# A change to a kernel

A Trainium2 kernel in raw Bass for eight cores. Each change is traced through the code before it is run; then its result is given, and at the end why.

## The inputs

From the reference program:

~~~python
D_MODEL = 1024
BATCH = 8
SEQ = 4096
DEPTH = 1
N_META = 16
BLOCK = 128
WINDOW = 128
HEAD_DIM = 64
A_HEADS = D_MODEL // 256
A_V_DIM = 2 * HEAD_DIM
A_WIDTH = A_HEADS * A_V_DIM
B_HEADS = D_MODEL // 128
B_KV_HEADS = max(1, B_HEADS // 4)
B_GROUP = B_HEADS // B_KV_HEADS
B_WIDTH = B_HEADS * HEAD_DIM
D_FF = -(-8 * D_MODEL // (3 * 256)) * 256
EPS = 1e-6
QA_W = A_HEADS * 2 * HEAD_DIM
KA_W = A_HEADS * 2 * HEAD_DIM
VA_W = A_WIDTH
QB_W = B_WIDTH
KB_W = B_KV_HEADS * HEAD_DIM
VB_W = B_KV_HEADS * HEAD_DIM
GATE_W = D_MODEL
PROJ_W = QA_W + KA_W + VA_W + QB_W + KB_W + VB_W + 2 * GATE_W
def setup_inputs(seed: int = 0) -> dict:
    key = jax.random.key(seed)
    ks = jax.random.split(key, 20)
    def w(k, shape, fan_in):
        return jax.random.normal(k, shape, jnp.float32) * (fan_in ** -0.5)
    def gain(k, shape):
        return 1.0 + 0.02 * jax.random.normal(k, shape, jnp.float32)
    return {
        "x": jax.random.normal(ks[0], (BATCH, SEQ, D_MODEL), jnp.float32),
        "meta_tokens": jax.random.normal(ks[1], (N_META, D_MODEL), jnp.float32),
        "norm_mix": gain(ks[2], (DEPTH, D_MODEL)),
        "w_in": w(ks[3], (DEPTH, D_MODEL, PROJ_W), D_MODEL),
        "lambda_q1": 0.1 * jax.random.normal(ks[4], (DEPTH, HEAD_DIM), jnp.float32),
        "lambda_k1": 0.1 * jax.random.normal(ks[5], (DEPTH, HEAD_DIM), jnp.float32),
        "lambda_q2": 0.1 * jax.random.normal(ks[6], (DEPTH, HEAD_DIM), jnp.float32),
        "lambda_k2": 0.1 * jax.random.normal(ks[7], (DEPTH, HEAD_DIM), jnp.float32),
        "subln_gain": gain(ks[8], (DEPTH, A_V_DIM)),
        "sink_logits": 0.5 * jax.random.normal(ks[9], (DEPTH, B_HEADS), jnp.float32),
        "w_branch_a": w(ks[10], (DEPTH, A_WIDTH, D_MODEL), A_WIDTH),
        "w_branch_b": w(ks[11], (DEPTH, B_WIDTH, D_MODEL), B_WIDTH),
        "w_out": w(ks[12], (DEPTH, D_MODEL, D_MODEL), D_MODEL),
        "norm_ffn": gain(ks[13], (DEPTH, D_MODEL)),
        "w_ff_gate": w(ks[14], (DEPTH, D_MODEL, D_FF), D_MODEL),
        "w_ff_up": w(ks[15], (DEPTH, D_MODEL, D_FF), D_MODEL),
        "w_ff_down": w(ks[16], (DEPTH, D_FF, D_MODEL), D_FF),
        "norm_final": gain(ks[17], (D_MODEL,)),
    }
~~~

## The kernel

This version passes the check below. Parts that the changes do not touch are left out, as marked.

~~~python
import numpy as np
import ml_dtypes
import concourse.bass as bass
import concourse.mybir as mybir
from concourse.bass_utils import run_bass_kernel_spmd
F32 = mybir.dt.float32
BF16 = mybir.dt.bfloat16
AF = mybir.ActivationFunctionType
ALU = mybir.AluOpType
AX = mybir.AxisListType
D = 1024
SEQ = 4096
NMETA = 16
L = SEQ + NMETA
DFF = 2816
PROJ_W = 4352
EPS = 1e-6
LAMBDA_INIT = 0.8 - 0.6 * 1.0
SLOPE_A = [2.0 ** (-2.0 * (i + 1)) for i in range(4)]
SLOPE_B = [2.0 ** (-1.0 * (i + 1)) for i in range(8)]
NEG = -8.0 * 30000.0 * 16.0
THR = 60.0
HEADS = (3, 2, 1, 0)
NW = 9
UNITS = 42
SBUF_LO, SBUF_HI = 16512, 229344
class Arena:
    def __init__(self, nc, base, limit):
        self.nc = nc
        self.off = base
        self.limit = limit
        self.n = 0
    def alloc(self, name, shape, dt):
        nbytes = int(np.prod(shape[1:])) * (2 if dt == BF16 else 4)
        o = (self.off + 63) // 64 * 64
        assert o + nbytes <= self.limit, (name, o, nbytes, self.limit)
        self.off = o + nbytes
        self.n += 1
        return self.nc.alloc_sbuf_tensor_at(f"{name}_{self.n}", list(shape), dt, offset=o)
def make_consts():
    kl = np.arange(128, dtype=np.float64)[:, None]
    cst = np.zeros((128, 288), np.float64)
# ... lines 43 to 63 left out
def first_order():
    jobs, order = [], []
    def job(kind, t, i, on):
        jobs.append(dict(j=len(jobs), kind=kind, t=t, i=i, on=on))
        order.append(("job", jobs[-1]))
# ... lines 69 to 93 left out
    count = {"a": 0, "v": 0}
# ... lines 95 to 101 left out
    for T in range(8):
# ... lines 103 to 130 left out
def kv_range(T, h):
    slope = SLOPE_A[h]
    blocks = ([j for j in range(0, 4 * T) if slope * (128.0 * (4 * T - j - 1) + 1.0) < THR] + list(range(4 * T, 4 * T + 4))
              + [j for j in range(4 * T + 4, 32) if slope * (128.0 * (j - 4 * T - 4) + 1.0) < THR])
    return min(blocks), max(blocks) + 1
# ... lines 136 to 145 left out
        for br in range(2):
            yield "Y", T, f, br
    for blk in range(4):
        for half in range(2):
# ... lines 150 to 159 left out
    for half in range(2):
        for blk in range(4):
            for k in range(6):
                yield "dn", T, half, blk, k
def ring_job(step):
    k = step[0]
    if k == "G":
        return step[:4], step[4] == 0, step[4] == 1
    if k == "W":
        return step[:4], step[4] == 0, step[4] == 1
    if k == "gu":
        return step[:4], step[4] == 0, step[4] == 1
    if k == "dn":
        return step[:4], step[4] == 0, step[4] == 5
    if k in ("Y", "tr", "yt", "bt"):
        return step, True, True
    return None, False, False
class Order:
    def __init__(self, tiles):
        self.tiles = tiles
        self.steps = []
        self.at = dict(pe=0.0, act=0.0, dve=0.0, pool=0.0)
        self.ready = {("q", 0): 20.0}
        self.bank = [0.0, 0.0]
        self.jobs = 0
        self.of = {}
        self.later = []
        self.done = set()
    def run(self, engine, need, cost):
        t = max([self.at[engine]] + [self.ready.get(n, 0.0) for n in need]) + cost
        self.at[engine] = t
        return t
    def claim(self, name):
        self.of[name] = self.jobs % 2
        self.jobs += 1
    def emit(self, st):
        self.steps.append(st)
        self.done.add(st if st[0] not in "sv" else (st[0], st[1]["n"]))
        k, rd = st[0], self.ready
        if k == "s":
            it = st[1]
            n = it["n"]
            rd["s"] = self.run("pe", [("half", n - 1)], 0.84 if it.get("ty", -1) >= 0 else 0.41) + 0.15
            for half in range(2):
                if it["bias"]:
                    rd["b"] = self.run("dve", ["s"], 0.7) + 0.1
                rd["p", n] = self.run("act", ["b" if it["bias"] else "s", ("pv", n - 2)], 0.6) + 0.12
                if half == 0:
                    rd["half", n] = rd["p", n]
        elif k == "v":
            it = st[1]
            n = it["n"]
            rd["pv", n] = self.run("pe", [("p", n)] + ([("g", it["grp"] - 1)] if it["first"] else []), 0.455) + 0.15
            if it["last"] and it["br"] == "A":
                rd["g", it["grp"]] = self.run("dve", [("pv", n)] + (["accfree"] if it["first_group"] else []),
                                              1.4 if it["gname"] == "diag" else 1.85) + 0.1
                if it["last_group"]:
                    self.later += [("fin", it["T"], it["h"], kk) for kk in range(5)] + [("yt", it["T"], it["h"])]
            elif it["last"]:
                rd["g", it["grp"]] = rd["bt", it["i"]] = self.run("dve", [("pv", n)], 1.4) + 0.1
                self.later.append(("bt", it["T"], it["i"]))
# ... lines 221 to 285 left out
        k, rd = st[0], self.ready
# ... lines 287 to 312 left out
    def needs(self, st):
        k = st[0]
        if k == "yt":
            return [("yt", st[1], st[2])]
        if k == "bt":
            return [("bt", st[2])]
        if k == "Y":
            return [("sg", st[1], st[2])]
        if k == "W":
            return [("m", st[1]), ("x", st[1], st[2])]
        if k == "tr":
            return [("hs", st[1], st[2])]
        if k == "gu" and st[2:] == (0, 0, 0):
            return [("mT", st[1])]
        if k == "dn" and st[2] == 0 and st[3] == 0:
            return [("hid", st[1])]
        return []
# ... lines 330 to 339 left out
            if it["tile_start"] and it["T"] == 1:
# ... lines 341 to 345 left out
        elif k in ("yt", "bt"):
# ... lines 347 to 355 left out
        elif k == "tr":
            return ("rs", st[1], st[2]) in done
        elif k == "sq":
            return st[1] == 0 or ("fsq", st[1] - 1, 3) in done
        elif k == "rs":
            m = st[1] * 4 + st[2]
            return m < 2 or ("tr", (m - 2) // 4, (m - 2) % 4) in done
        return True
    def when(self, st):
        k, rd = st[0], self.ready
        if k == "s":
            it = st[1]
            need = [("half", it["n"] - 1)] + ([("q", it["T"])] if it["tile_start"] else [])
        elif k == "v":
            it = st[1]
            need = [("p", it["n"])] + ([("g", it["grp"] - 1)] if it["first"] else [])
        elif k == "fin":
            need = [(None, ("rr", st[1], st[2]), None, ("sq", st[1], st[2]), ("ss", st[1], st[2]))[st[3]]]
        elif k == "sq":
            need = [("W", st[1], st[2])]
        elif k == "fsq":
            need = [("dn", st[1], st[2])]
        elif k in ("rs", "fo", "lx"):
            need = [st]
        else:
            name, first, last = ring_job(st)
            need = self.needs(st)
            if first:
                rd["bank"] = self.bank[self.jobs % 2]
                need = need + ["bank"]
        return max([0.0] + [rd.get(n, 0.0) for n in need])
    def build(self):
        att = []
        items = [it for tile in self.tiles for it in tile]
        for it in items:
            att.append(("s", it))
            if it["n"] > 0:
                att.append(("v", items[it["n"] - 1]))
        att.append(("v", items[-1]))
        fill = [st for T in range(-1, 8) for st in fill_steps(T)]
        weight = [0.0]
        for k, it in att:
# ... lines 398 to 400 left out
        for i, (k, it) in enumerate(att):
            T = it["T"]
# ... lines 403 to 405 left out
        for T in range(-1, 8):
# ... lines 407 to 460 left out
    jobs = {}
# ... lines 462 to 484 left out
def build_nc():
    nc = bass.Bass("TRN2", target_bir_lowering=False)
    def din(name, shape, dt=F32):
        return nc.dram_tensor(name, list(shape), dt, kind="ExternalInput").ap()
# ... lines 489 to 507 left out
    out = nc.dram_tensor("out", [SEQ, D], F32, kind="ExternalOutput").ap()
    w_scr = nc.dram_tensor("w_scr", [UNITS, 128, 2048], BF16, kind="Internal").ap()
    k_scr = nc.dram_tensor("k_scr", [4, 128, 4096], BF16, kind="Internal").ap()
    v_scr = nc.dram_tensor("v_scr", [4, 128, 32, 129], BF16, kind="Internal").ap()
    qa_scr = nc.dram_tensor("qa_scr", [8, 128, 4, 512], BF16, kind="Internal").ap()
    qb_scr = nc.dram_tensor("qb_scr", [8, 128, 4, 512], BF16, kind="Internal").ap()
    g_scr = nc.dram_tensor("g_scr", [64, 128, 2, 512], F32, kind="Internal").ap()
    PSF = nc.alloc_psum_tensor("psf", [128, 8 * 512], F32)
    PS3 = PSF.ap().rearrange("p (b n) -> p b n", n=512)
    def bank(i):
        return PS3[:, i, :]
    def bankb(i):
        return PSF.ap()[:, i * 512:(i + 1) * 512].bitcast(BF16)
    A = Arena(nc, SBUF_LO, SBUF_HI)
    ident = A.alloc("ident", [128, 128], BF16)
    cst = A.alloc("cst", [128, 288], F32)
# ... lines 524 to 538 left out
    KV_K = [A.alloc("kvk", [128, 4096], BF16) for _ in range(2)]
    KV_V = [A.alloc("kvv", [128, 32, 129], BF16) for _ in range(2)]
# ... lines 541 to 543 left out
    Pt = [A.alloc("Pt", [128, 2, 512], BF16) for _ in range(2)]
    wtab = A.alloc("wtab", [128, 896], F32)
    bwt = A.alloc("bwt", [128, 3, 2, 512], BF16)
# ... lines 547 to 570 left out
    G = Arena(nc, area_g, SBUF_HI)
# ... lines 572 to 575 left out
    B = Arena(nc, area_g, SBUF_HI)
# ... lines 577 to 588 left out
    H = Arena(nc, hid_at, B.off)
# ... lines 590 to 592 left out
    QT = [QT0, QT1]
# ... lines 594 to 596 left out
    def sem(name):
        return nc.alloc_semaphore(name)
# ... lines 599 to 605 left out
    t_first, a_first, v_first = sem("t_first"), sem("a_first"), sem("v_first")
    d_kst, d_vst, d_qst, d_scr = sem("d_kst"), sem("d_vst"), [sem("d_qst0"), sem("d_qst1")], [sem(f"d_scr{i}") for i in range(4)]
    d_tab, d_q, d_kv = sem("d_tab"), [sem("d_q0"), sem("d_q1")], [sem("d_kv0"), sem("d_kv1")]
    t_s, v_b, a_p, t_pv, v_g = sem("t_s"), sem("v_b"), sem("a_p"), sem("t_pv"), sem("v_g")
    v_y = sem("v_y")
    t_job, a_free, v_free = sem("t_job"), sem("a_free"), sem("v_free")
# ... lines 612 to 615 left out
    jobs1, order1, count1 = first_order()
    NJ1 = len(jobs1)
    tiles = attention_items()
    steps = Order(tiles).build()
    ring, ring_no = ring_tables(steps)
    NCONST = 9
    GLAST = ring["G", 7, 7, 1]["j"]
    first_b = min(it["grp"] for it in tiles[0] if it["br"] == "B")
    def block_rows(kb):
        return 16 if kb == 0 else 128
    def oreg(s, qb):
        ri = qb * 2 + s
        return 3 + ri // 3, (ri % 3) * 129, ri
    def sbank(n, half):
        return (2 * n + half) % 3
    def rbank(name):
        return 6 + ring[name]["j"] % 2
    def freed(name):
        return ring[name]["free"][1]
    def gate_slot(T, f):
        if f in (0, 7):
            return 0, 2 * T + (1 if f == 0 else 2)
        return f, T + 1
    def unit(T, kind, *a):
        if kind == "Y":
            f, br = a
            return T * UNITS + (f // 4) * 2 + br
        if kind == "W":
            half, part = a
            return T * UNITS + 4 + half * 2 + part
        if kind == "gu":
            f, sel = a
            return T * UNITS + 8 + f // 2 * 2 + sel
        half, k = a
        return T * UNITS + 30 + half * 6 + k
    def scr_group(u):
        return 0 if u < 8 else 1 if u < 18 else 2 if u < 30 else 3
    SCR_ALL = (8, 10, 12, 12)
    def units_done(st):
        if st[0] == "Y" and st[2] in (3, 7):
            return [unit(st[1], "Y", st[2], st[3])]
        if st[0] == "W" and st[2] == 3 and st[4] == 1:
            return [unit(st[1], "W", st[3], 0), unit(st[1], "W", st[3], 1)]
        if st[0] == "gu" and st[2] % 2 == 1 and st[4] == 1:
            return [unit(st[1], "gu", st[2], st[3])]
        if st[0] == "dn" and st[3] == 3:
            return [unit(st[1], "dn", st[2], st[4])]
        return []
    def program_tensor(pe):
        pe.wait_ge(d_id, 32)
        seen = set()
        for what, arg in order1:
# ... lines 668 to 695 left out
            if jb["j"] >= 6:
                back = jobs1[jb["j"] - 6]
                if back["on"] == "a":
                    pe.wait_ge(a_first, back["done"])
                else:
                    pe.wait_ge(v_first, back["done"])
            for c in range(8):
                if kind == "K":
# ... lines 704 to 724 left out
                    ins = pe.matmul(bank(b)[:16, 0:128], lhsT=Zm[:, c, :], rhs=Wkvb[:, c, 128:256],
                                    start=(c == 0), stop=(c == 7))
                elif kind == "Q":
                    ins = pe.matmul(bank(b), lhsT=Wq[:, c, i * 128:(i + 1) * 128], rhs=Zt[t][:, c, :],
                                    start=(c == 0), stop=(c == 7))
                else:
                    ins = pe.matmul(bank(b), lhsT=Wqb[:, c, i * 128:(i + 1) * 128], rhs=Zt[t][:, c, :],
                                    start=(c == 0), stop=(c == 7))
            ins.then_inc(t_first, 1)
        pe.wait_ge(d_wg, 64)
        def claim(name):
            j = ring[name]["j"]
            if j >= 2:
                on, count = ring_no[j - 2]["free"]
                if on == "a":
                    pe.wait_ge(a_free, count)
                else:
                    pe.wait_ge(v_free, count)
        def weights(u):
            pe.wait_ge(d_w[u % NW], 16 * (u // NW + 1))
            return Wr[u % NW]
        for st in steps:
            k = st[0]
            if k == "s":
                it = st[1]
                n, T, rows, blk = it["n"], it["T"], it["rows"], it["blk"]
                if n == 0:
                    pe.wait_ge(a_first, count1["a"])
                    pe.wait_ge(v_first, count1["v"])
                if it["br"] == "B" and it["grp"] == first_b:
                    pe.wait_ge(d_tab, 32)
                if it["tile_start"]:
                    pe.wait_ge(d_q[T % 2], 32 * (T // 2 + 1))
                if it["head_start"]:
                    pe.wait_ge(d_kv[it["kv"] % 2], 32 * (it["kv"] // 2 + 1))
                if n > 0:
                    pe.wait_ge(a_p, 2 * n - 1)
                if it["br"] == "A":
                    kt = Kmeta[:, it["h"], :] if blk < 0 else KV_K[it["kv"] % 2][:, blk * 128:(blk + 1) * 128]
                    for s in range(2):
                        ins = pe.matmul(PS3[:rows, sbank(n, s), :], lhsT=kt[s * 64:(s + 1) * 64, :],
                                        rhs=QT[T % 2][s * 64:(s + 1) * 64, it["h"], :], start=True, stop=True)
                else:
                    c0 = 0 if blk < 0 else 16 + 128 * blk
                    q0 = (it["i"] % 4) * 128
                    if blk >= 0:
                        for g in range(2):
                            pe.matmul(PS3[:, sbank(n, g), :], lhsT=ident[:, :], rhs=bwt[:, it["ty"], g, :],
                                      start=True, stop=False, skip_group_check=True)
                    for g in range(2):
                        ins = pe.matmul(PS3[:rows, sbank(n, g), :].rearrange("p (r q) -> p r q", q=128),
                                        lhsT=KTb[g * 64:(g + 1) * 64, c0:c0 + rows],
                                        rhs=QTb[T % 2][g * 64:(g + 1) * 64, :, q0:q0 + 128], start=(blk < 0), stop=True,
                                        skip_group_check=True)
                ins.then_inc(t_s, 1)
            elif k == "v":
                it = st[1]
                n, rows, blk = it["n"], it["rows"], it["blk"]
                pe.wait_ge(a_p, 2 * n + 2)
                if it["first"] and it["grp"] > 0:
                    pe.wait_ge(v_g, it["grp"])
                if it["br"] == "A":
                    va = Vmeta[:rows, it["h"], :] if blk < 0 else KV_V[it["kv"] % 2][:, blk, :]
                    for qb in range(4):
                        for s in range(2):
                            ob, oo, ri = oreg(s, qb)
                            ins = pe.matmul(PS3[:, ob, oo:oo + 129], lhsT=Pt[n % 2][:rows, s, qb * 128:(qb + 1) * 128],
                                            rhs=va, start=(it["first"] and ri % 3 == 0), stop=it["last"],
                                            skip_group_check=True)
                else:
                    for g in range(2):
                        for r in range(4):
                            ins = pe.matmul(PS3[:, 3 + g, r * 65:(r + 1) * 65],
                                            lhsT=Pt[n % 2][:rows, g, r * 128:(r + 1) * 128], rhs=Vb[:rows, blk + 1, g, :],
                                            start=(it["first"] and r == 0), stop=it["last"], skip_group_check=True)
                ins.then_inc(t_pv, 1)
            elif k == "yt":
                T, h = st[1:]
                claim(st)
                pe.wait_ge(v_y, T * 4 + HEADS.index(h) + 1)
                for qb in range(4):
                    ins = pe.transpose(out=bankb(rbank(st))[:, qb * 128:(qb + 1) * 128], in_=ybf4[:, qb, :],
                                       identity=ident[:, :])
                ins.then_inc(t_job, 1)
            elif k == "bt":
# ... lines 810 to 888 left out
    def program_scalar(act):
        def square_in(kb):
            rows = block_rows(kb)
            act.wait_ge(d_xt[kb % 4], 16 * (kb // 4 + 1))
            if kb > 0:
                act.wait_ge(a_sq, kb)
            act.activation(out=junk[:rows, :], in_=xt[kb % 4][:rows, :], func=AF.Square, scale=1.0 / 32.0,
                           accum_out=stt[:rows, kb % 4, 0:1]).then_inc(a_sq, 1)
        square_in(0)
        square_in(1)
        for what, arg in order1:
            if what == "turn":
                if arg + 2 < 33:
                    square_in(arg + 2)
                if arg == 20:
                    act.wait_ge(d_const, 16 * NCONST)
                    act.activation(out=esink[:], in_=esink[:], func=AF.Exp).then_inc(a_lam, 1)
                    act.wait_ge(v_lam, 2)
                    act.activation(out=lams[:, 2:4], in_=lams[:, 0:2], func=AF.Exp).then_inc(a_lam, 1)
                continue
            jb = arg
# ... lines 910 to 913 left out
            if kind == "Q":
                if i == 0 and t > 0:
                    act.wait_ge(d_qst[0], 16 * t)
                act.activation(out=qst[0][:, i, :], in_=bank(b), func=AF.Copy).then_inc(a_first, 1)
            elif kind == "QB":
                if i == 0 and t > 0:
                    act.wait_ge(d_qst[1], 16 * t)
                act.activation(out=qst[1][:, i, :], in_=bank(b), func=AF.Copy).then_inc(a_first, 1)
            elif kind == "VB":
                act.activation(out=Vb[:, 1 + 4 * t + i, :, 0:64], in_=bank(b)[:, 0:128].rearrange("p (g d) -> p g d", d=64),
                               func=AF.Copy).then_inc(a_first, 1)
            elif kind == "Km":
                act.activation(out=Kmeta[:, i, :], in_=bank(b)[:, 0:16], func=AF.Copy).then_inc(a_first, 1)
            else:
                act.activation(out=KTb[:, 0:16], in_=bank(b)[:, 0:16], func=AF.Copy).then_inc(a_first, 1)
        for st in steps:
            k = st[0]
            if k == "s":
                it = st[1]
                n, rows, T, blk = it["n"], it["rows"], it["T"], it["blk"]
                if n >= 2:
                    act.wait_ge(t_pv, n - 1)
                for half in range(2):
                    if it["bias"]:
                        act.wait_ge(v_b, 2 * it["nb"] + half + 1)
                    elif half == 0:
                        act.wait_ge(t_s, n + 1)
                    if it["br"] == "A" and it["gname"] != "diag":
                        h = it["h"]
                        col = h * 32 + (4 * T - blk) if it["gname"] == "below" else 128 + h * 32 + (blk - 4 * T - 4)
                        act.activation(out=Pt[n % 2][:, half, :], in_=PS3[:, sbank(n, half), :], func=AF.Exp, scale=0.125,
                                       bias=cst[:, col:col + 1]).then_inc(a_p, 1)
                    else:
                        act.activation(out=Pt[n % 2][:rows, half, :], in_=PS3[:rows, sbank(n, half), :], func=AF.Exp,
                                       scale=0.125).then_inc(a_p, 1)
            elif k == "G" and st[4] == 1:
                t, f, br, part = st[1:]
                q = t * 8 + f
                act.wait_ge(t_job, ring[st[:4]]["j"] + 1)
                g = 2 * q + br
                if g >= 4:
                    act.wait_ge(d_gst[g % 4], 16 * (g // 4))
                act.activation(out=gst[g % 4][:, :], in_=bank(rbank(st[:4])), func=AF.Tanh, scale=0.5).then_inc(a_free, 1)
            elif k == "sq":
                T, blk = st[1:]
                m = T * 4 + blk
                act.wait_ge(v_free, freed(("W", T, blk, 1)))
# ... lines 961 to 967 left out
            elif k == "gu" and st[3] == 0 and st[4] == 1:
                T, f = st[1:3]
                act.wait_ge(t_job, ring[st[:4]]["j"] + 1)
                if T * 22 + f >= 2:
                    pT, pf = divmod(T * 22 + f - 2, 22)
                    act.wait_ge(v_free, freed(("gu", pT, pf, 1)))
                act.activation(out=tg[f % 2][:, :], in_=bank(rbank(st[:4])), func=AF.Tanh, scale=0.5).then_inc(a_tg, 1)
            elif k == "fsq":
                T, blk = st[1:]
# ... lines 977 to 983 left out
    def program_vector(ve):
        nch = [0]
        def chain(ins):
            ins.then_inc(v_chain, 1)
            nch[0] += 1
        ve.wait_ge(d_id, 32)
        def norm_in(kb):
            rows = block_rows(kb)
            ve.wait_ge(p_rs, kb + 1)
            if kb >= 2:
                ve.wait_ge(t_tr, kb - 1)
            ve.tensor_scalar(out=xs[kb % 2][:rows, :], in0=xt[kb % 4][:rows, :], scalar1=stt[:rows, 4 + kb % 4, 0:1],
                             scalar2=None, op0=ALU.mult).then_inc(v_xs, 1)
        norm_in(0)
        ve.wait_ge(p_ones, 3)
        for what, arg in order1:
            if what == "turn":
# ... lines 1001 to 1007 left out
                ve.tensor_tensor(out=zt, in0=pv[:, :, 0:rows],
                                 in1=gmix[:, :].unsqueeze(2).broadcast_to([128, 8, rows]), op=ALU.mult).then_inc(v_zh, 1)
                if kb == 20:
                    ve.wait_ge(d_const, 16 * NCONST)
# ... lines 1012 to 1015 left out
                    for i in range(2):
                        ve.wait_ge(v_chain, 2 + i)
                        ve.tensor_reduce(out=lams[:, i:i + 1], in_=lamj[:, i, :], axis=AX.X, op=ALU.add).then_inc(v_lam, 1)
                    ve.wait_ge(a_lam, 2)
                    chain(ve.tensor_tensor(out=lams[:, 5:6], in0=lams[:, 3:4], in1=lams[:, 2:3], op=ALU.subtract))
# ... lines 1021 to 1028 left out
            if kind == "K":
                if i == 0 and t > 0:
                    ve.wait_ge(d_kst, 16 * t)
                ve.tensor_copy(out=kst[:, i, :], in_=bank(b)).then_inc(v_first, 1)
            elif kind == "KB":
                ve.tensor_copy(out=KTb[:, 16 + 512 * t:16 + 512 * (t + 1)], in_=bank(b)).then_inc(v_first, 1)
            elif kind == "V":
                if i == 0 and t > 0:
                    ve.wait_ge(d_vst, 16 * t)
                ve.tensor_copy(out=vst[:, :, i, 0:128], in_=bank(b).rearrange("p (h n) -> p h n", n=128)).then_inc(v_first, 1)
            elif kind == "Vm":
                ve.tensor_copy(out=Vmeta[:16, :, 0:128],
                               in_=bank(b)[:16, :].rearrange("p (h n) -> p h n", n=128)).then_inc(v_first, 1)
            else:
                ve.tensor_copy(out=Vb[:16, 0, :, 0:64],
                               in_=bank(b)[:16, 0:128].rearrange("p (g d) -> p g d", d=64)).then_inc(v_first, 1)
        ve.wait_ge(d_tab, 32)
        flat = acc[:].rearrange("p r c -> p (r c)")
        for st in steps:
            k = st[0]
            if k == "s" and st[1]["bias"]:
                it = st[1]
                ve.wait_ge(t_s, it["n"] + 1)
                for s in range(2):
                    sb = PS3[:, sbank(it["n"], s), :]
                    off = 384 - 128 * (it["blk"] - 4 * it["T"])
                    ve.scalar_tensor_tensor(out=sb, in0=wtab[:, off:off + 512], scalar=-8.0 * SLOPE_A[it["h"]],
                                            in1=sb, op0=ALU.mult, op1=ALU.add).then_inc(v_b, 1)
            elif k == "v" and st[1]["last"] and st[1]["br"] == "A":
                it = st[1]
                gname, h = it["gname"], it["h"]
                ve.wait_ge(t_pv, it["n"] + 1)
                if it["grp"] > 0:
                    ve.wait_ge(v_g, it["grp"])
                hn = it["T"] * 4 + HEADS.index(h)
                if it["first_group"] and hn > 0:
                    ve.wait_ge(p_acc, hn)
                    ve.wait_ge(v_rr, hn)
                if gname == "diag":
                    pieces = [(3, 0, 0, 387, 0), (4, 0, 3, 387, 0), (5, 0, 6, 258, 0)]
                else:
                    pieces = [(3, 0, 0, 258, 0), (3, 258, 2, 129, 1), (4, 0, 3, 129, 1), (4, 129, 4, 258, 2), (5, 0, 6, 258, 3)]
                base = 256 if gname == "below" else 272
                for ob, oo, ri, w, qb in pieces:
                    cap = cst[:, base + h * 4 + qb:base + h * 4 + qb + 1]
                    src = PS3[:, ob, oo:oo + w]
                    dst = flat[:, ri * 129:ri * 129 + w]
                    if it["first_group"] and gname == "diag":
                        ins = ve.tensor_copy(out=dst, in_=src)
                    elif it["first_group"]:
                        ins = ve.tensor_scalar(out=dst, in0=src, scalar1=cap, scalar2=None, op0=ALU.mult)
                    elif gname == "diag":
                        ins = ve.tensor_tensor(out=dst, in0=src, in1=dst, op=ALU.add)
                    else:
                        ins = ve.scalar_tensor_tensor(out=dst, in0=src, scalar=cap, in1=dst, op0=ALU.mult, op1=ALU.add)
                ins.then_inc(v_g, 1)
            elif k == "v" and st[1]["last"]:
                it = st[1]
                i = it["i"]
                ve.wait_ge(t_pv, it["n"] + 1)
                ov = PS3[:, 3:5, 0:260].rearrange("p g (r e) -> p g r e", e=65)
                chain(ve.tensor_tensor(out=d8[:, 0, :].rearrange("p (g r) -> p g r", g=2), in0=ov[:, :, :, 64],
                                       in1=esink[:, :].rearrange("p (g r) -> p g r", g=2), op=ALU.add))
                ve.wait_ge(v_chain, nch[0])
                chain(ve.reciprocal(out=d8[:, 1, :], in_=d8[:, 0, :]))
                ve.wait_ge(v_chain, nch[0])
                if i >= 2:
                    ve.wait_ge(t_job, ring["bt", (i - 2) // 4, i - 2]["j"] + 1)
                for g in range(2):
                    ins = ve.tensor_tensor(out=ybb[i % 2][:, g * 256:(g + 1) * 256].rearrange("p (r d) -> p r d", d=64),
                                           in0=ov[:, g, :, 0:64],
                                           in1=d8[:, 1, g * 4:(g + 1) * 4].unsqueeze(2).broadcast_to([128, 4, 64]), op=ALU.mult)
                ins.then_inc(v_g, 1)
            elif k == "fin":
                T, h, kk = st[1:]
                hn = T * 4 + HEADS.index(h)
                if kk == 0:
# ... lines 1106 to 1110 left out
                    ve.wait_ge(v_chain, nch[0])
                    ve.tensor_scalar(out=rn4[:, :], in0=rr8[:, :, 1], scalar1=neglam, scalar2=None, op0=ALU.mult).then_inc(v_rr, 1)
                elif kk == 3:
                    ve.wait_ge(p_sq, hn + 1)
                    ve.tensor_reduce(out=ss4[:, 0, :], in_=t4[:, :, :], axis=AX.X, op=ALU.add).then_inc(v_ss, 1)
                elif kk == 4:
                    ve.wait_ge(p_ss, hn + 1)
                    if hn > 0:
                        ve.wait_ge(t_job, ring["yt", (hn - 1) // 4, HEADS[(hn - 1) % 4]]["j"] + 1)
                    for qb in range(4):
                        ins = ve.scalar_tensor_tensor(out=ybf4[:, qb, :], in0=yv4[:, qb, :], scalar=ss4[:, 1, qb:qb + 1],
                                                      in1=subln[:, :], op0=ALU.mult, op1=ALU.mult)
                    ins.then_inc(v_y, 1)
            elif k == "yt":
                T, h = st[1:]
                ve.wait_ge(t_job, ring[st]["j"] + 1)
                if T > 0:
                    ve.wait_ge(t_job, ring["Y", T - 1, 7, 1]["j"] + 1)
                ve.tensor_copy(out=yT[:, h, :], in_=bankb(rbank(st))[:, 0:512]).then_inc(v_free, 1)
            elif k == "bt":
                T, i = st[1:]
                ve.wait_ge(t_job, ring[st]["j"] + 1)
                ve.tensor_copy(out=yT[:, 4:8, (i % 4) * 128:(i % 4 + 1) * 128],
                               in_=bankb(rbank(st))[:, 0:512].rearrange("p (c t) -> p c t", t=128)).then_inc(v_free, 1)
            elif k == "Y":
                T, f, br = st[1:]
                slot, use = gate_slot(T, f)
                ve.wait_ge(t_job, ring[st]["j"] + 1)
                if br == 0:
                    ve.wait_ge(d_sg[slot], 16 * use)
                ve.scalar_tensor_tensor(out=sgG[slot][:, br, :], in0=sgG[slot][:, br, :], scalar=1.0, in1=bank(rbank(st)),
                                        op0=ALU.add, op1=ALU.mult).then_inc(v_free, 1)
            elif k == "W" and st[4] == 1:
                T, blk, half = st[1:4]
                ve.wait_ge(t_job, ring[st[:4]]["j"] + 1)
                ve.wait_ge(d_x[blk], 16 * (T + 1))
                ve.scalar_tensor_tensor(out=h1[:, blk, half * 512:(half + 1) * 512], in0=bank(rbank(st[:4])), scalar=0.5,
                                        in1=h1[:, blk, half * 512:(half + 1) * 512], op0=ALU.mult, op1=ALU.add).then_inc(v_free, 1)
            elif k == "rs":
                T, blk = st[1:]
                m = T * 4 + blk
                ve.wait_ge(p_rs2, m + 1)
                if m >= 2:
                    ve.wait_ge(t_job, ring["tr", (m - 2) // 4, (m - 2) % 4]["j"] + 1)
                ve.tensor_scalar(out=hsb[blk % 2][:, :], in0=h1[:, blk, :], scalar1=stt[:, blk, 2:3], scalar2=None,
                                 op0=ALU.mult).then_inc(v_hs, 1)
            elif k == "tr":
                T, blk = st[1:]
                pv = bankb(rbank(st)).rearrange("p (c t) -> p c t", t=128)
                ve.wait_ge(t_job, ring[st]["j"] + 1)
                ve.tensor_tensor(out=mT[:, :, blk * 128:(blk + 1) * 128], in0=pv[:, :, :],
                                 in1=gffn[:, :].unsqueeze(2).broadcast_to([128, 8, 128]), op=ALU.mult).then_inc(v_free, 1)
            elif k == "gu" and st[3] == 1 and st[4] == 1:
                T, f = st[1:3]
                gate, up = ("gu", T, f, 0), ("gu", T, f, 1)
                ve.wait_ge(a_tg, T * 22 + f + 1)
                ve.scalar_tensor_tensor(out=tg[f % 2][:, :], in0=tg[f % 2][:, :], scalar=1.0, in1=bank(rbank(gate)),
                                        op0=ALU.add, op1=ALU.mult).then_inc(v_free, 1)
                ve.wait_ge(t_job, ring[up]["j"] + 1)
                ve.wait_ge(v_free, freed(gate))
                ve.tensor_tensor(out=hidT[:, f, :], in0=tg[f % 2][:, :], in1=bank(rbank(up)), op=ALU.mult).then_inc(v_free, 1)
            elif k == "dn" and st[4] == 5:
                T, half, blk = st[1:4]
                ve.wait_ge(t_job, ring[st[:4]]["j"] + 1)
                ve.scalar_tensor_tensor(out=h1[:, blk, half * 512:(half + 1) * 512], in0=bank(rbank(st[:4])), scalar=0.5,
                                        in1=h1[:, blk, half * 512:(half + 1) * 512], op0=ALU.mult, op1=ALU.add).then_inc(v_free, 1)
            elif k == "fo":
                T, blk = st[1:]
                ve.wait_ge(p_rsf, T * 4 + blk + 1)
                ve.scalar_tensor_tensor(out=h1[:, blk, :], in0=h1[:, blk, :], scalar=stt[:, 4 + blk, 2:3], in1=gfin[:, :],
                                        op0=ALU.mult, op1=ALU.mult).then_inc(v_o, 1)
    def program_gpsimd(po):
        nch = [0]
        def root(dst, src, eps):
            po.tensor_scalar(out=src, in0=src, scalar1=eps, scalar2=None, op0=ALU.add).then_inc(p_chain, 1)
            nch[0] += 1
            po.wait_ge(p_chain, nch[0])
            return po.tensor_tensor(out=dst, in0=src, in1=mhalf[:src.shape[0], 0:src.shape[1]], op=ALU.pow)
# ... lines 1189 to 1206 left out
        def load_wg(j):
            po.dma_start(out=Wg[:, :, j * 512:(j + 1) * 512],
                         in_=w_in[:, 2304 + j * 512:2304 + (j + 1) * 512].rearrange("(c p) n -> p c n", p=128)).then_inc(d_wg, 16)
# ... lines 1210 to 1233 left out
        for kb in range(33):
            rows = block_rows(kb)
            po.wait_ge(a_sq, kb + 1)
            root(stt[:rows, 4 + kb % 4, 0:1], stt[:rows, kb % 4, 0:1], EPS).then_inc(p_rs, 1)
            if 2 <= kb < 6:
                load_weights(kb - 2)
# ... lines 1240 to 1243 left out
        def load_q(T):
            po.dma_start(out=QT[T % 2][:], in_=qa_scr[T]).then_inc(d_q[T % 2], 16)
            po.dma_start(out=QTb[T % 2][:], in_=qb_scr[T]).then_inc(d_q[T % 2], 16)
        def load_kv(kv):
            T, h = kv // 4, HEADS[kv % 4]
            b0, b1 = kv_range(T, h)
            po.dma_start(out=KV_K[kv % 2][:, b0 * 128:b1 * 128], in_=k_scr[h][:, b0 * 128:b1 * 128]).then_inc(d_kv[kv % 2], 16)
            po.dma_start(out=KV_V[kv % 2][:, b0:b1, :], in_=v_scr[h][:, b0:b1, :]).then_inc(d_kv[kv % 2], 16)
        po.wait_ge(t_first, NJ1)
        po.wait_ge(a_first, count1["a"])
        po.wait_ge(v_first, count1["v"])
        po.wait_ge(v_zh, 33)
        po.wait_ge(d_kst, 128)
# ... lines 1257 to 1262 left out
        for st in steps:
# ... lines 1264 to 1272 left out
            elif k == "G" and st[3:] == (1, 1):
                if st[1:3] == (0, 7):
                    po.wait_ge(t_job, ring[st[:4]]["j"] + 1)
                    load_q(1)
                if st[2] % 2 == 1 and st[1] > 0 and 7 + st[1] * 4 + st[2] // 2 < 30:
                    cast_unit(7 + st[1] * 4 + st[2] // 2)
            elif k == "fin" and st[3] == 1:
# ... lines 1280 to 1283 left out
                po.tensor_tensor(out=yv4[:, :, :], in0=accv[:, :, 0, 0:128],
                                 in1=rr8[:, :, 0].unsqueeze(2).broadcast_to([128, 4, 128]), op=ALU.mult).then_inc(p_chain, 1)
                nch[0] += 1
                po.tensor_tensor(out=t4[:, :, :], in0=accv[:, :, 1, 0:128],
                                 in1=rn4[:, :].unsqueeze(2).broadcast_to([128, 4, 128]), op=ALU.mult).then_inc(p_acc, 1)
            elif k == "fin" and st[3] == 2:
                hn = st[1] * 4 + HEADS.index(st[2])
                po.wait_ge(p_chain, nch[0])
                po.wait_ge(p_acc, hn + 1)
                po.tensor_tensor(out=yv4[:, :, :], in0=yv4[:, :, :], in1=t4[:, :, :], op=ALU.add).then_inc(p_chain, 1)
                nch[0] += 1
                po.wait_ge(p_chain, nch[0])
                po.tensor_tensor(out=t4[:, :, :], in0=yv4[:, :, :], in1=yv4[:, :, :], op=ALU.mult).then_inc(p_sq, 1)
            elif k == "fin" and st[3] == 3:
                hn = st[1] * 4 + HEADS.index(st[2])
# ... lines 1299 to 1310 left out
            elif k == "Y" and st[3] == 1:
# ... lines 1312 to 1315 left out
                po.wait_ge(v_free, freed(st))
                po.tensor_tensor(out=mT[:, f, :], in0=sgG[slot][:, 0, :], in1=sgG[slot][:, 1, :], op=ALU.add).then_inc(p_m, 1)
    def program_sync(sp):
        def load_block(kb):
            if kb >= 4:
                sp.wait_ge(v_xs, kb - 3)
            sp.dma_start(out=xt[kb % 4][:, :], in_=x[(kb - 1) * 128:kb * 128, :]).then_inc(d_xt[kb % 4], 16)
        sp.dma_start(out=xt[0][:16, :], in_=meta).then_inc(d_xt[0], 16)
        load_block(1)
        sp.dma_start(out=ident[:], in_=ident_d).then_inc(d_id, 16)
        load_block(2)
        sp.dma_start(out=gmix[:], in_=n_mix.rearrange("(c p) -> p c", p=128), allow_slow_non_contiguous=True).then_inc(d_id, 16)
        load_block(3)
        load_block(4)
        def load_consts():
            sp.dma_start(out=cst[:], in_=cst_d).then_inc(d_const, 16)
            sp.dma_start(out=gffn[:], in_=n_ffn.rearrange("(c p) -> p c", p=128), allow_slow_non_contiguous=True).then_inc(d_const, 16)
            sp.dma_start(out=gfin[:], in_=n_fin.partition_broadcast(128)).then_inc(d_const, 16)
            sp.dma_start(out=subln[:], in_=subln_d.partition_broadcast(128)).then_inc(d_const, 16)
            sp.dma_start(out=esink[:], in_=sink_d.partition_broadcast(128)).then_inc(d_const, 16)
            for i in range(4):
                sp.dma_start(out=lamt[:, i, :], in_=lam_in[i].partition_broadcast(128)).then_inc(d_const, 16)
        for what, arg in order1:
# ... lines 1339 to 1346 left out
            if kind == "K" and i == 3:
                sp.wait_ge(v_first, jb["done"])
                sp.dma_start(out=k_scr[:, :, 512 * t:512 * (t + 1)].rearrange("h p n -> p h n"), in_=kst[:]).then_inc(d_kst, 16)
            elif kind == "V" and i == 3:
                sp.wait_ge(v_first, jb["done"])
                sp.dma_start(out=v_scr[:, :, 4 * t:4 * t + 4, :].rearrange("h p k n -> p h k n"), in_=vst[:]).then_inc(d_vst, 16)
            elif kind == "Q" and i == 3:
# ... lines 1354 to 1368 left out
        def load_unit(u):
            w = u % UNITS
            n = 1024 if w in (35, 41) else 2048
            if u < UNITS:
                sp.wait_ge(d_scr[scr_group(u)], 16 * SCR_ALL[scr_group(u)])
            sp.dma_start(out=Wr[u % NW][:, 0:n], in_=w_scr[w][:, 0:n]).then_inc(d_w[u % NW], 16)
        def load_gates(T, f):
            slot = gate_slot(T, f)[0]
            sp.dma_start(out=sgG[slot][:], in_=g_scr[T * 8 + f]).then_inc(d_sg[slot], 16)
        def load_x(T, blk):
            m = T * 4 + blk
            sp.dma_start(out=h1[:, blk, :], in_=x[128 * m:128 * (m + 1), :]).then_inc(d_x[blk], 16)
        nu = 0
        for st in steps:
# ... lines 1383 to 1408 left out
            elif k == "Y" and st[2:] == (1, 1):
                T = st[1]
                sp.wait_ge(p_m, 8 * T + 1)
                load_gates(T, 7)
            elif k == "W" and st[2:] == (0, 1, 1) and st[1] < 7:
                T = st[1]
# ... lines 1415 to 1438 left out
        for blk in range(4):
# ... lines 1440 to 1450 left out
    cst, wt, bw, ident = make_consts()
# ... lines 1452 to 1467 left out
~~~

## The check

Each version is built for the chip and then run in the instruction-level simulator with its race detector on. The run must end, and the outputs must be finite and agree with the reference within bounds. A version can fail by a data race, a semaphore race, a deadlock, NaN or inf, wrong values, a read of memory that it has not written, or a refusal by the build. The simulator fills memory that was never written with NaN and refuses most reads of bytes that still belong to an earlier tile. The race detector takes semaphore waits and drains, with what follows from them, as order. Queue order serves between TensorE's matmuls and transposes, except in the row-tile case below; on another engine it does not order a compute instruction's write after an earlier compute instruction's read, whatever the distance. It also counts as data races, when nothing orders them, two engines on one PSUM bank and 32-partition quadrant, reads included; two matmuls from different row tiles of one tiling mode into one bank and quadrant; and two Pool instructions in which different Q7 cores both read or both write the same 16 partitions, the cores being counted from each operand's start partition. A wait on an engine's compute instruction covers its earlier compute instructions. Most reads of SBUF or PSUM bytes last written under another tensor's name are refused, padding included.

## Change 1, to the kernel above

~~~diff
--- before.py
+++ after.py
@@ -180,7 +180,7 @@
         self.steps = []
         self.at = dict(pe=0.0, act=0.0, dve=0.0, pool=0.0)
         self.ready = {("q", 0): 20.0}
-        self.bank = [0.0, 0.0]
+        self.bank = [0.0, 0.0, 0.0]
         self.jobs = 0
         self.of = {}
         self.later = []
@@ -190,7 +190,7 @@
         self.at[engine] = t
         return t
     def claim(self, name):
-        self.of[name] = self.jobs % 2
+        self.of[name] = self.jobs % 3
         self.jobs += 1
     def emit(self, st):
         self.steps.append(st)
@@ -199,13 +199,10 @@
         if k == "s":
             it = st[1]
             n = it["n"]
-            rd["s"] = self.run("pe", [("half", n - 1)], 0.84 if it.get("ty", -1) >= 0 else 0.41) + 0.15
-            for half in range(2):
-                if it["bias"]:
-                    rd["b"] = self.run("dve", ["s"], 0.7) + 0.1
-                rd["p", n] = self.run("act", ["b" if it["bias"] else "s", ("pv", n - 2)], 0.6) + 0.12
-                if half == 0:
-                    rd["half", n] = rd["p", n]
+            rd["s"] = self.run("pe", [("p", n - 1)], 0.84 if it.get("ty", -1) >= 0 else 0.41) + 0.15
+            if it["bias"]:
+                rd["b"] = self.run("dve", ["s"], 1.4) + 0.1
+            rd["p", n] = self.run("act", ["b" if it["bias"] else "s", ("pv", n - 2)], 1.07) + 0.12
         elif k == "v":
             it = st[1]
             n = it["n"]
@@ -365,7 +362,7 @@
         k, rd = st[0], self.ready
         if k == "s":
             it = st[1]
-            need = [("half", it["n"] - 1)] + ([("q", it["T"])] if it["tile_start"] else [])
+            need = [("p", it["n"] - 1)] + ([("q", it["T"])] if it["tile_start"] else [])
         elif k == "v":
             it = st[1]
             need = [("p", it["n"])] + ([("g", it["grp"] - 1)] if it["first"] else [])
@@ -381,7 +378,7 @@
             name, first, last = ring_job(st)
             need = self.needs(st)
             if first:
-                rd["bank"] = self.bank[self.jobs % 2]
+                rd["bank"] = self.bank[self.jobs % 3]
                 need = need + ["bank"]
         return max([0.0] + [rd.get(n, 0.0) for n in need])
     def build(self):
@@ -625,11 +622,9 @@
         return 16 if kb == 0 else 128
     def oreg(s, qb):
         ri = qb * 2 + s
-        return 3 + ri // 3, (ri % 3) * 129, ri
-    def sbank(n, half):
-        return (2 * n + half) % 3
+        return 2 + ri // 3, (ri % 3) * 129, ri
     def rbank(name):
-        return 6 + ring[name]["j"] % 2
+        return 5 + ring[name]["j"] % 3
     def freed(name):
         return ring[name]["free"][1]
     def gate_slot(T, f):
@@ -734,8 +729,8 @@
         pe.wait_ge(d_wg, 64)
         def claim(name):
             j = ring[name]["j"]
-            if j >= 2:
-                on, count = ring_no[j - 2]["free"]
+            if j >= 3:
+                on, count = ring_no[j - 3]["free"]
                 if on == "a":
                     pe.wait_ge(a_free, count)
                 else:
@@ -758,21 +753,21 @@
                 if it["head_start"]:
                     pe.wait_ge(d_kv[it["kv"] % 2], 32 * (it["kv"] // 2 + 1))
                 if n > 0:
-                    pe.wait_ge(a_p, 2 * n - 1)
+                    pe.wait_ge(a_p, n)
                 if it["br"] == "A":
                     kt = Kmeta[:, it["h"], :] if blk < 0 else KV_K[it["kv"] % 2][:, blk * 128:(blk + 1) * 128]
                     for s in range(2):
-                        ins = pe.matmul(PS3[:rows, sbank(n, s), :], lhsT=kt[s * 64:(s + 1) * 64, :],
+                        ins = pe.matmul(PS3[:rows, s, :], lhsT=kt[s * 64:(s + 1) * 64, :],
                                         rhs=QT[T % 2][s * 64:(s + 1) * 64, it["h"], :], start=True, stop=True)
                 else:
                     c0 = 0 if blk < 0 else 16 + 128 * blk
                     q0 = (it["i"] % 4) * 128
                     if blk >= 0:
                         for g in range(2):
-                            pe.matmul(PS3[:, sbank(n, g), :], lhsT=ident[:, :], rhs=bwt[:, it["ty"], g, :],
+                            pe.matmul(PS3[:, g, :], lhsT=ident[:, :], rhs=bwt[:, it["ty"], g, :],
                                       start=True, stop=False, skip_group_check=True)
                     for g in range(2):
-                        ins = pe.matmul(PS3[:rows, sbank(n, g), :].rearrange("p (r q) -> p r q", q=128),
+                        ins = pe.matmul(PS3[:rows, g, :].rearrange("p (r q) -> p r q", q=128),
                                         lhsT=KTb[g * 64:(g + 1) * 64, c0:c0 + rows],
                                         rhs=QTb[T % 2][g * 64:(g + 1) * 64, :, q0:q0 + 128], start=(blk < 0), stop=True,
                                         skip_group_check=True)
@@ -780,7 +775,7 @@
             elif k == "v":
                 it = st[1]
                 n, rows, blk = it["n"], it["rows"], it["blk"]
-                pe.wait_ge(a_p, 2 * n + 2)
+                pe.wait_ge(a_p, n + 1)
                 if it["first"] and it["grp"] > 0:
                     pe.wait_ge(v_g, it["grp"])
                 if it["br"] == "A":
@@ -794,7 +789,7 @@
                 else:
                     for g in range(2):
                         for r in range(4):
-                            ins = pe.matmul(PS3[:, 3 + g, r * 65:(r + 1) * 65],
+                            ins = pe.matmul(PS3[:, 2 + g, r * 65:(r + 1) * 65],
                                             lhsT=Pt[n % 2][:rows, g, r * 128:(r + 1) * 128], rhs=Vb[:rows, blk + 1, g, :],
                                             start=(it["first"] and r == 0), stop=it["last"], skip_group_check=True)
                 ins.then_inc(t_pv, 1)
@@ -933,19 +928,18 @@
                 n, rows, T, blk = it["n"], it["rows"], it["T"], it["blk"]
                 if n >= 2:
                     act.wait_ge(t_pv, n - 1)
-                for half in range(2):
-                    if it["bias"]:
-                        act.wait_ge(v_b, 2 * it["nb"] + half + 1)
-                    elif half == 0:
-                        act.wait_ge(t_s, n + 1)
-                    if it["br"] == "A" and it["gname"] != "diag":
-                        h = it["h"]
-                        col = h * 32 + (4 * T - blk) if it["gname"] == "below" else 128 + h * 32 + (blk - 4 * T - 4)
-                        act.activation(out=Pt[n % 2][:, half, :], in_=PS3[:, sbank(n, half), :], func=AF.Exp, scale=0.125,
-                                       bias=cst[:, col:col + 1]).then_inc(a_p, 1)
-                    else:
-                        act.activation(out=Pt[n % 2][:rows, half, :], in_=PS3[:rows, sbank(n, half), :], func=AF.Exp,
-                                       scale=0.125).then_inc(a_p, 1)
+                if it["bias"]:
+                    act.wait_ge(v_b, it["nb"] + 1)
+                else:
+                    act.wait_ge(t_s, n + 1)
+                if it["br"] == "A" and it["gname"] != "diag":
+                    h = it["h"]
+                    col = h * 32 + (4 * T - blk) if it["gname"] == "below" else 128 + h * 32 + (blk - 4 * T - 4)
+                    act.activation(out=Pt[n % 2][:, :, :], in_=PS3[:, 0:2, :], func=AF.Exp, scale=0.125,
+                                   bias=cst[:, col:col + 1]).then_inc(a_p, 1)
+                else:
+                    act.activation(out=Pt[n % 2][:rows, :, :], in_=PS3[:rows, 0:2, :], func=AF.Exp,
+                                   scale=0.125).then_inc(a_p, 1)
             elif k == "G" and st[4] == 1:
                 t, f, br, part = st[1:]
                 q = t * 8 + f
@@ -1049,11 +1043,10 @@
             if k == "s" and st[1]["bias"]:
                 it = st[1]
                 ve.wait_ge(t_s, it["n"] + 1)
-                for s in range(2):
-                    sb = PS3[:, sbank(it["n"], s), :]
-                    off = 384 - 128 * (it["blk"] - 4 * it["T"])
-                    ve.scalar_tensor_tensor(out=sb, in0=wtab[:, off:off + 512], scalar=-8.0 * SLOPE_A[it["h"]],
-                                            in1=sb, op0=ALU.mult, op1=ALU.add).then_inc(v_b, 1)
+                off = 384 - 128 * (it["blk"] - 4 * it["T"])
+                ve.scalar_tensor_tensor(out=PS3[:, 0:2, :], in0=wtab[:, off:off + 512].unsqueeze(1).broadcast_to([128, 2, 512]),
+                                        scalar=-8.0 * SLOPE_A[it["h"]], in1=PS3[:, 0:2, :], op0=ALU.mult,
+                                        op1=ALU.add).then_inc(v_b, 1)
             elif k == "v" and st[1]["last"] and st[1]["br"] == "A":
                 it = st[1]
                 gname, h = it["gname"], it["h"]
@@ -1065,9 +1058,9 @@
                     ve.wait_ge(p_acc, hn)
                     ve.wait_ge(v_rr, hn)
                 if gname == "diag":
-                    pieces = [(3, 0, 0, 387, 0), (4, 0, 3, 387, 0), (5, 0, 6, 258, 0)]
+                    pieces = [(2, 0, 0, 387, 0), (3, 0, 3, 387, 0), (4, 0, 6, 258, 0)]
                 else:
-                    pieces = [(3, 0, 0, 258, 0), (3, 258, 2, 129, 1), (4, 0, 3, 129, 1), (4, 129, 4, 258, 2), (5, 0, 6, 258, 3)]
+                    pieces = [(2, 0, 0, 258, 0), (2, 258, 2, 129, 1), (3, 0, 3, 129, 1), (3, 129, 4, 258, 2), (4, 0, 6, 258, 3)]
                 base = 256 if gname == "below" else 272
                 for ob, oo, ri, w, qb in pieces:
                     cap = cst[:, base + h * 4 + qb:base + h * 4 + qb + 1]
@@ -1086,7 +1079,7 @@
                 it = st[1]
                 i = it["i"]
                 ve.wait_ge(t_pv, it["n"] + 1)
-                ov = PS3[:, 3:5, 0:260].rearrange("p g (r e) -> p g r e", e=65)
+                ov = PS3[:, 2:4, 0:260].rearrange("p g (r e) -> p g r e", e=65)
                 chain(ve.tensor_tensor(out=d8[:, 0, :].rearrange("p (g r) -> p g r", g=2), in0=ov[:, :, :, 64],
                                        in1=esink[:, :].rearrange("p (g r) -> p g r", g=2), op=ALU.add))
                 ve.wait_ge(v_chain, nch[0])
~~~

### Trace

1. The hunks, in diff order.
 - `Order`: `self.bank` gains a third entry, and `claim` and `when` use `% 3`. Score steps are modelled whole: ("p", n-1) replaces ("half", n-1), and one exp costs 1.07.
 - `oreg` starts at bank 2; `sbank` is removed; `rbank` is `5 + j % 3`.
 - TensorE: ring claim looks back 3; score waits `a_p >= n`; scores use banks 0 and 1; PV waits `a_p >= n+1`; branch B accumulates in banks 2 and 3.
 - ScalarE: one exp per item over `PS3[:rows, 0:2, :]`; bias wait is `v_b >= nb+1`.
 - VectorE: one bias instruction over banks 0 and 1; `pieces` and `ov` move down one bank.

2. Bank map. Scores use 0 and 1. `oreg` gives ri 0..7: ri 0-2 in bank 2, 3-5 in bank 3, 6-7 in bank 4. Widths are 3*129 = 387 and 2*129 = 258 fp32, below 512. Branch B uses 4*65 = 260 columns of banks 2 and 3. The ring has 5, 6, 7. Every bank from 0 to 7 has one role in the main phase, so no two roles meet.

3. Do the evacuations follow the move? Diag pieces are (2,0,0,387), (3,0,3,387), (4,0,6,258), agreeing with `oreg`. For the others, (2,258,2,129) is ri 2, query block 1; (3,0,3,129) is ri 3, block 1; (3,129,4,258) is ri 4-5; (4,0,6,258) is ri 6-7. `cap` indices are unchanged. `ov = PS3[:, 2:4, 0:260]` agrees with the B matmuls. The starts `ri % 3 == 0` fall at ri 0, 3 and 6, the first matmul of each bank. Under the Trainium skill's PSUM page, the first flagged matmul clears the bank's bits and later columns overwrite, so the accumulation survives.

4. `a_p` counts, first trips. Item 0: no `a_p` wait, exp raises it to 1. Item 1 waits `a_p >= 1`, so both halves of item 0 are read before banks 0 and 1 are rewritten. PV of item 0 waits `a_p >= 1`, after both halves of the `Pt[0]` rows that it reads are written. Middle trip n = 50: score waits 50, meaning exps 0..49 are complete; PV waits 51. Last trip N-1: score waits N-1, PV waits N, and exactly N increments exist. No printed `a_p` waiter keeps a factor of 2. Any use in the unprinted parts of `program_gpsimd` or `program_sync` cannot be checked.

5. `Pt` reuse. Exp n waits `t_pv >= n-1`, which is PV of n-2 finished, before writing `Pt[n % 2]`. For n = 2 the value is 1, PV of item 0. The slot is free. PV reads `Pt[:rows, s, ...]`, and the single exp writes `Pt[:rows, :, :]`, so a 16-row meta item reads only 16 written rows.

6. Does the bias count close? Each biased item now adds one to `v_b`; exp waits `nb + 1`. First biased item: nb = 0, wait 1. Tenth: nb = 9, wait 10. The old expression `2*nb + half + 1` shows that nb numbers biased items from zero. VectorE first waits `t_s >= n+1`, after both score matmuls. Exp's `v_b` wait then implies `t_s`. TensorE, VectorE and ScalarE thus reach banks 0 and 1 strictly in turn.

7. New operands. The bias instruction takes SBUF `wtab[:, off:off+512]` broadcast to [128, 2, 512] and one PSUM input, `PS3[:, 0:2, :]`; only one tensor input comes from PSUM. Output is fp32 at the same addresses as in1, element for element. Offset runs 384, 256, 128, 0; the end at 384 is 896, the table width. The exp reads 2 banks, 1024 fp32 per partition, within the 4K PSUM free limit that the Trainium skill's ScalarE page gives.

8. Row tiles. For A, s = 0 uses rows 0-63 into bank 0 and s = 1 uses rows 64-127 into bank 1. For B, g = 0 and g = 1 do the same after the identity matmuls. Each bank therefore sees one half-row tile position per item, and item n+1 follows through `a_p`. No cross-tile write lands in one bank unsynchronised.

9. Ring with 3 banks. Job j lands in 5 + j % 3, and its predecessor there is j-3; `claim` waits for that job's `free` on the freeing engine. Jobs 0, 1, 2 wait for nothing; 3 waits for 0; 10 waits for 7, both in bank 6. Each reader waits `t_job >= j+1`, except VectorE at a gate's bank, which waits `a_tg`, raised by ScalarE after its own `t_job` wait. A gate/up pair occupies two banks and is released at up's last step; with three banks that is looser than with two, so no new cycle appears. Every printed `free` wait refers to a job of the same step or of an earlier one in the one global list.

10. Is bank 5 free of first-phase data when job 0 writes it? Job 0 had bank 6 and now has 5. First-phase jobs recycle after 6, so up to six evacuations can be open after the last one. The waits on all `a_first` and `v_first` stand inside `if n == 0` of a score step; before the loop only `pe.wait_ge(d_wg, 64)` stands. `self.ready = {("q", 0): 20.0}` makes it possible that `G` steps precede score 0. The bank chosen for first-phase `b`, the place of the `load_wg` calls and the emission loop of `build` are left out, so an unordered access here is possible but not shown by printed lines.

11. Scheduler names. Printed writers and readers of ("half", n) both go; ("p", n) for n = -1 defaults to 0.0. `of` gives 0..2 and `self.bank` has three entries. `bank` modelling in the left-out part of `emit` presumably indexes through `of`, but that is unseen. Model times only reorder steps; `may` and semaphores keep order, with part of `may` unprinted.

12. Weighing. Counts, bank map, operands and reuse distances agree throughout. The riskiest new access is ring job 0 in bank 5 against the last first-phase evacuations; for main-phase reuse `pe.wait_ge(a_free, count)` or its `v_free` twin, taken from `ring_no[j - 3]`, closes it, while the start rests on unseen lines. A data race there is the main alternative. The forecast is that the version passes.

Verdict before the run: it passes the check (chance of passing: 66 in 100).

### Result

The version failed with a data race.

~~~text
PsumBankConflict: PSUM bank conflict (core 0): Activation READ(psf) and the earlier PE WRITE(psf) both use PSUM bank 5, partitions 0-31, and nothing orders them: the earlier instruction is PE instruction #1672 and engine Activation is only synchronized with PE instructions through #1656.
Prior Instruction I-2057 :  PE Matmult out=[dt.float32@psf_set+2560:[[4096, 128], [1, 512]]] in=[dt.bfloat16@Zt_201_97_set+3584:[[4096, 128], [1, 512]], dt.bfloat16@Wg_209_105_set+14336:[[16384, 128], [1, 128]]] start_tensor_calc=False stop_tensor_calc=True tile_size=(128, 128) tile_position=(0, 0)  update:S[t_job]++1
Current Instruction I-22235 : ACT Activation out=[dt.bfloat16@qst_113_92_set+1024:[[2048, 128], [1, 512]]] in=[dt.float32@psf_set+2560:[[4096, 128], [1, 512]], 0, 1, 0] func=ActivationFunctionType.Copy  update:S[a_first]++1
~~~

## Trying a fix

Step 10 found this. PE #1672 is job 0: offset 2560 is bank 5, `Wg` offset 14336 is chunk 7, and it increments `t_job`. The unordered reader copies into `qst`, updating `a_first`. Full first-phase waits must precede the loop, covering VectorE readers too.

~~~diff
--- before.py
+++ after.py
@@ -728,4 +728,6 @@
             ins.then_inc(t_first, 1)
         pe.wait_ge(d_wg, 64)
+        pe.wait_ge(a_first, count1["a"])
+        pe.wait_ge(v_first, count1["v"])
         def claim(name):
             j = ring[name]["j"]
@@ -744,7 +746,4 @@
                 it = st[1]
                 n, T, rows, blk = it["n"], it["T"], it["rows"], it["blk"]
-                if n == 0:
-                    pe.wait_ge(a_first, count1["a"])
-                    pe.wait_ge(v_first, count1["v"])
                 if it["br"] == "B" and it["grp"] == first_b:
                     pe.wait_ge(d_tab, 32)
~~~

Every TensorE step now follows all first-phase evacuations, so job 0 cannot enter bank 5 early. Both totals are reached before ScalarE and VectorE enter their step loops, so the earlier wait should close no cycle. Score 0 keeps its order because the waits only move up. What remains is an order in unprinted lines that leaned on the two-job claim, or a two-bank assumption in the left-out part of `emit`; both look unlikely. Chance of passing: 87 in 100.

The patched version passed the check.

The run shows that no other fault that the check can find hid behind the bank 5 conflict; the patched version was not run on a chip. It cures the fault and keeps all of change 1. "must precede the loop" is too strong: the waits could also stand in `claim` at ring job 0, kept under `n == 0` as well. The moved waits also order the early gate matmuls after evacuations of other banks, which this fault does not require.

## Why change 1 failed

The rule that decides the case is in the Trainium skill's PSUM page: accesses by two engines to one bank and quadrant must be ordered by a semaphore, reads included. Before the change, `6 + ring[name]["j"] % 2` kept the ring out of bank 5, whose main-phase writers were PV matmuls behind the score-0 waits. On a chip the outcome depends on timing: a collision error, or gate values copied as Q data (not run).

The trace in hindsight. Step 10 asked the right question, "Is bank 5 free of first-phase data when job 0 writes it?", then set it aside as "possible but not shown by printed lines". The printed lines went further. `jobs1[jb["j"] - 6]` points to six rotating banks, and a passing ring that stayed in 6 and 7 leaves 0 to 5 for them. Step 9 had already noted that jobs 0, 1 and 2 "wait for nothing". `self.ready = {("q", 0): 20.0}` holds score 0 back in the model while fill steps may run. Together these made an unguarded write of bank 5 the likelier reading.

Step 2 checked roles only "in the main phase", so the hand-over between phases was missing from its bank map. Step 12 named a closing line for reuse but none for the first use. The patched version supplies it ahead of the loop.

Step 8 is also loose: the branch B identity matmul uses all 128 rows, so a bank does not see only "one half-row tile position per item". No fault followed from that.

To carry over. When a change moves a PSUM ring onto a bank that an earlier phase also used, check that the ring's first job in that bank is ordered after the earlier phase's evacuations of that bank, by a wait of its own or by an earlier one. A reuse guard that starts at job 3 does not cover jobs 0 to 2.
